# Phase-1 memory-query evacuation, spacing of memory-attention score units, and timing of the gate spills to DRAM

A Trainium2 kernel in Tile, reviewed for correctness before it was run.

## The reference

~~~python
import jax, jax.numpy as jnp
from jax import lax
import numpy as np
D_MODEL = 1024
BATCH = 1
SEQ = 2048
DEPTH = 1
GRID_W = 64
MEM_TOKENS = 256
MLSTM_HEADS = 4
MLSTM_QK_DIM = 64
MLSTM_V_DIM = 128
MLSTM_CHUNK = 64
MLSTM_CONV = 5
NA_HEADS = 8
NA_HEAD_DIM = 32
NA_WIN_ROWS = 8
NA_WIN_COLS = 16
MEM_HEADS = 4
MEM_HEAD_DIM = 64
N_BRANCH = 3
D_FF = 4 * D_MODEL
EPS = 1e-6
MLSTM_QK_W = MLSTM_HEADS * MLSTM_QK_DIM
MLSTM_V_W = MLSTM_HEADS * MLSTM_V_DIM
NA_W = NA_HEADS * NA_HEAD_DIM
MEM_W = MEM_HEADS * MEM_HEAD_DIM
IN_SPLITS = (2 * MLSTM_QK_W, MLSTM_V_W, MLSTM_V_W, 2 * MLSTM_HEADS, 2 * MLSTM_HEADS,
             3 * NA_W, MEM_W, N_BRANCH * D_MODEL)
D_IN = sum(IN_SPLITS)
kernel_name = 'hybrid_mlstm_natten_memxattn_block'
def rmsnorm(x, g):
    xf = x.astype(jnp.float32)
    y = xf * lax.rsqrt(jnp.mean(xf * xf, axis=-1, keepdims=True) + EPS)
    return (y * g.astype(jnp.float32)).astype(x.dtype)
def short_conv(x, w, b):
    c = x.shape[-1]
    y = lax.conv_general_dilated(
        x, w[:, None, :].astype(x.dtype), window_strides=(1,),
        padding=[(MLSTM_CONV // 2, MLSTM_CONV // 2)],
        dimension_numbers=('NWC', 'WIO', 'NWC'), feature_group_count=c)
    return y + b.astype(x.dtype)
def _mlstm_chunk_step(carry, inp):
    c_st, n_st, m_st = carry
    q, k, v, ig, lf = inp
    L = q.shape[-2]
    tril = jnp.tril(jnp.ones((L, L), dtype=bool))
    b = jnp.cumsum(lf, axis=-1)
    d_log = jnp.where(tril, b[..., :, None] - b[..., None, :] + ig[..., None, :], -jnp.inf)
    inter = b + m_st[..., None]
    m_t = jnp.maximum(inter, jnp.max(d_log, axis=-1))
    s = jnp.einsum('bhtd,bhsd->bhts', q, k) * jnp.exp(d_log - m_t[..., None])
    w_inter = jnp.exp(inter - m_t)
    num = (jnp.einsum('bhts,bhsv->bhtv', s, v)
           + w_inter[..., None] * jnp.einsum('bhvd,bhtd->bhtv', c_st, q))
    den = jnp.sum(s, axis=-1) + w_inter * jnp.einsum('bhd,bhtd->bht', n_st, q)
    h = num / jnp.maximum(jnp.abs(den), jnp.exp(-m_t))[..., None]
    b_last = b[..., -1]
    w_log = b_last[..., None] - b + ig
    m_new = jnp.maximum(b_last + m_st, jnp.max(w_log, axis=-1))
    decay = jnp.exp(b_last + m_st - m_new)
    ws = jnp.exp(w_log - m_new[..., None])
    c_new = decay[..., None, None] * c_st + jnp.einsum('bhs,bhsv,bhsd->bhvd', ws, v, k)
    n_new = decay[..., None] * n_st + jnp.einsum('bhs,bhsd->bhd', ws, k)
    return (c_new, n_new, m_new), h
def mlstm_chunkwise(q, k, v, ig, lf):
    bsz, s, nh, dk = q.shape
    dv = v.shape[-1]
    nc = s // MLSTM_CHUNK
    def chunks(a):
        a = a.reshape((bsz, nc, MLSTM_CHUNK, nh) + a.shape[3:])
        return jnp.swapaxes(jnp.moveaxis(a, 1, 0), 2, 3)
    init = (jnp.zeros((bsz, nh, dv, dk), jnp.float32),
            jnp.zeros((bsz, nh, dk), jnp.float32),
            jnp.full((bsz, nh), -jnp.inf, jnp.float32))
    _, hs = lax.scan(_mlstm_chunk_step, init,
                     (chunks(q), chunks(k), chunks(v), chunks(ig), chunks(lf)))
    return jnp.swapaxes(jnp.moveaxis(hs, 0, 1), 2, 3).reshape(bsz, s, nh, dv)
def neighbourhood_attention(q, k, v, rpb):
    bsz, s, nh, dh = q.shape
    rows = s // GRID_W
    win_r = min(NA_WIN_ROWS, rows)
    grid = lambda a: a.reshape(bsz, rows, GRID_W, nh, dh)
    qg, kg, vg = grid(q), grid(k), grid(v)
    row_start = jnp.clip(jnp.arange(rows) - win_r // 2, 0, rows - win_r)
    cols = jnp.arange(GRID_W)
    col_idx = (jnp.clip(cols - NA_WIN_COLS // 2, 0, GRID_W - NA_WIN_COLS)[:, None]
               + jnp.arange(NA_WIN_COLS))
    col_off = col_idx - cols[:, None] + (NA_WIN_COLS - 1)
    def one_row(r):
        rs = row_start[r]
        q_row = lax.dynamic_index_in_dim(qg, r, axis=1, keepdims=False)
        k_win = lax.dynamic_slice_in_dim(kg, rs, win_r, axis=1)[:, :, col_idx]
        v_win = lax.dynamic_slice_in_dim(vg, rs, win_r, axis=1)[:, :, col_idx]
        row_off = rs + jnp.arange(win_r) - r + (NA_WIN_ROWS - 1)
        bias = rpb[:, row_off[None, :, None], col_off[:, None, :]]
        sc = (jnp.einsum('bchd,bicjhd->bhcij', q_row, k_win).astype(jnp.float32)
              + bias.astype(jnp.float32)[None])
        p = jax.nn.softmax(sc.reshape(bsz, nh, GRID_W, win_r * NA_WIN_COLS), axis=-1)
        p = p.reshape(sc.shape).astype(v.dtype)
        return jnp.einsum('bhcij,bicjhd->bchd', p, v_win)
    out = lax.map(one_row, jnp.arange(rows))
    return jnp.moveaxis(out, 0, 1).reshape(bsz, s, nh * dh)
def memory_cross_attention(q, mem_n, w_mem_kv, g_mem_q, g_mem_k):
    bsz, s, _ = q.shape
    m = mem_n.shape[1]
    k, v = jnp.split(mem_n @ w_mem_kv, 2, axis=-1)
    q = rmsnorm(q.reshape(bsz, s, MEM_HEADS, MEM_HEAD_DIM), g_mem_q) * (MEM_HEAD_DIM ** -0.5)
    k = rmsnorm(k.reshape(bsz, m, MEM_HEADS, MEM_HEAD_DIM), g_mem_k)
    v = v.reshape(bsz, m, MEM_HEADS, MEM_HEAD_DIM)
    sc = jnp.einsum('bshd,bmhd->bhsm', q, k).astype(jnp.float32)
    p = jax.nn.softmax(sc, axis=-1).astype(v.dtype)
    return jnp.einsum('bhsm,bmhd->bshd', p, v).reshape(bsz, s, MEM_W)
def hybrid_layer(x, mem, g_mix, w_in, conv_w, conv_b, b_igate, b_fgate, g_mlstm, w_proj_mlstm,
                 g_na_q, g_na_k, rpb, w_proj_na, g_mem, w_mem_kv, g_mem_q, g_mem_k,
                 w_proj_mem, w_out, g_ffn, w_up, w_down):
    bsz, s, _ = x.shape
    h = rmsnorm(x, g_mix)
    z = h @ w_in
    split_idx = np.cumsum(np.array(IN_SPLITS))[:-1]
    qk_m, v_m, o_m, i_pre, f_pre, qkv_na, q_mem, gate_pre = jnp.split(z, split_idx, axis=-1)
    qk_m = jax.nn.silu(short_conv(qk_m, conv_w, conv_b))
    q_m, k_m = jnp.split(qk_m, 2, axis=-1)
    q_m = q_m.reshape(bsz, s, MLSTM_HEADS, MLSTM_QK_DIM).astype(jnp.float32) * (MLSTM_QK_DIM ** -0.5)
    k_m = k_m.reshape(bsz, s, MLSTM_HEADS, MLSTM_QK_DIM).astype(jnp.float32)
    vv = v_m.reshape(bsz, s, MLSTM_HEADS, MLSTM_V_DIM).astype(jnp.float32)
    i_log = i_pre.reshape(bsz, s, 2, MLSTM_HEADS).astype(jnp.float32) + b_igate.astype(jnp.float32)
    f_log = jax.nn.log_sigmoid(f_pre.reshape(bsz, s, 2, MLSTM_HEADS).astype(jnp.float32)
                               + b_fgate.astype(jnp.float32))
    flip = lambda a: jnp.flip(a, axis=1)
    h_fwd = mlstm_chunkwise(q_m, k_m, vv, i_log[:, :, 0], f_log[:, :, 0])
    h_bwd = flip(mlstm_chunkwise(flip(q_m), flip(k_m), flip(vv),
                                 flip(i_log[:, :, 1]), flip(f_log[:, :, 1])))
    h_m = rmsnorm(h_fwd + h_bwd, g_mlstm.reshape(MLSTM_HEADS, MLSTM_V_DIM))
    h_m = (h_m.reshape(bsz, s, MLSTM_V_W) * jax.nn.sigmoid(o_m.astype(jnp.float32))).astype(x.dtype)
    q_na, k_na, v_na = jnp.split(qkv_na.reshape(bsz, s, 3, NA_HEADS, NA_HEAD_DIM), 3, axis=2)
    q_na = rmsnorm(q_na[:, :, 0], g_na_q) * (NA_HEAD_DIM ** -0.5)
    k_na = rmsnorm(k_na[:, :, 0], g_na_k)
    h_na = neighbourhood_attention(q_na, k_na, v_na[:, :, 0], rpb)
    h_mem = memory_cross_attention(q_mem, rmsnorm(mem, g_mem), w_mem_kv, g_mem_q, g_mem_k)
    gates = jax.nn.sigmoid(gate_pre).reshape(bsz, s, N_BRANCH, D_MODEL)
    y = (gates[:, :, 0] * (h_m @ w_proj_mlstm)
         + gates[:, :, 1] * (h_na @ w_proj_na)
         + gates[:, :, 2] * (h_mem @ w_proj_mem))
    x = x + y @ w_out
    u = rmsnorm(x, g_ffn) @ w_up
    return x + jnp.square(jax.nn.relu(u)) @ w_down
def setup_inputs(seed: int = 0) -> dict:
    key = jax.random.key(seed)
    ks = jax.random.split(key, 24)
    nrm = lambda k, shape, scale: jax.random.normal(k, shape, jnp.float32) * scale
    gain = lambda k, shape: 1.0 + 0.1 * jax.random.normal(k, shape, jnp.float32)
    L = DEPTH
    f_bias = (jnp.linspace(3.0, 6.0, MLSTM_HEADS, dtype=jnp.float32)[None, None, :]
              + nrm(ks[8], (L, 2, MLSTM_HEADS), 0.1))
    return {
        'x': nrm(ks[0], (BATCH, SEQ, D_MODEL), 1.0),
        'mem': nrm(ks[1], (BATCH, MEM_TOKENS, D_MODEL), 1.0),
        'g_mix': gain(ks[2], (L, D_MODEL)),
        'w_in': nrm(ks[3], (L, D_MODEL, D_IN), D_MODEL ** -0.5),
        'conv_w': nrm(ks[4], (L, MLSTM_CONV, 2 * MLSTM_QK_W), MLSTM_CONV ** -0.5),
        'conv_b': nrm(ks[5], (L, 2 * MLSTM_QK_W), 0.02),
        'b_igate': nrm(ks[6], (L, 2, MLSTM_HEADS), 0.1),
        'b_fgate': f_bias,
        'g_mlstm': gain(ks[7], (L, MLSTM_V_W)),
        'w_proj_mlstm': nrm(ks[9], (L, MLSTM_V_W, D_MODEL), MLSTM_V_W ** -0.5),
        'g_na_q': gain(ks[10], (L, NA_HEAD_DIM)),
        'g_na_k': gain(ks[11], (L, NA_HEAD_DIM)),
        'rpb': nrm(ks[12], (L, NA_HEADS, 2 * NA_WIN_ROWS - 1, 2 * NA_WIN_COLS - 1), 0.1),
        'w_proj_na': nrm(ks[13], (L, NA_W, D_MODEL), NA_W ** -0.5),
        'g_mem': gain(ks[14], (L, D_MODEL)),
        'w_mem_kv': nrm(ks[15], (L, D_MODEL, 2 * MEM_W), D_MODEL ** -0.5),
        'g_mem_q': gain(ks[16], (L, MEM_HEAD_DIM)),
        'g_mem_k': gain(ks[17], (L, MEM_HEAD_DIM)),
        'w_proj_mem': nrm(ks[18], (L, MEM_W, D_MODEL), MEM_W ** -0.5),
        'w_out': nrm(ks[19], (L, D_MODEL, D_MODEL), D_MODEL ** -0.5),
        'g_ffn': gain(ks[20], (L, D_MODEL)),
        'w_up': nrm(ks[21], (L, D_MODEL, D_FF), D_MODEL ** -0.5),
        'w_down': nrm(ks[22], (L, D_FF, D_MODEL), D_FF ** -0.5),
    }
def reference(x, mem, g_mix, w_in, conv_w, conv_b, b_igate, b_fgate, g_mlstm, w_proj_mlstm,
              g_na_q, g_na_k, rpb, w_proj_na, g_mem, w_mem_kv, g_mem_q, g_mem_k,
              w_proj_mem, w_out, g_ffn, w_up, w_down):
    for l in range(DEPTH):
        x = hybrid_layer(x, mem, g_mix[l], w_in[l], conv_w[l], conv_b[l], b_igate[l], b_fgate[l],
                         g_mlstm[l], w_proj_mlstm[l], g_na_q[l], g_na_k[l], rpb[l], w_proj_na[l],
                         g_mem[l], w_mem_kv[l], g_mem_q[l], g_mem_k[l], w_proj_mem[l], w_out[l],
                         g_ffn[l], w_up[l], w_down[l])
    return x
_drawn_inputs = setup_inputs
def setup_inputs(seed=0):
    import zlib
    import numpy as np
    out = dict(_drawn_inputs(seed))
    spreads = {}
    factors = {'conv_b': 32.004,
     'b_igate': 64.0,
     'g_na_q': 6.629,
     'g_na_k': 6.582,
     'rpb': 28.737,
     'g_mem': 6.754,
     'g_mem_q': 8.0,
     'g_mem_k': 8.0,
     'g_mlstm': 7.255}
    for name, (base, spread) in spreads.items():
        noise = np.random.default_rng([zlib.crc32(name.encode()), seed]).standard_normal(out[name].shape)
        drawn = base * np.exp(spread * noise) if base else spread * noise
        out[name] = __import__('jax').numpy.asarray(drawn.astype(out[name].dtype))
    for name, factor in factors.items():
        out[name] = (out[name] * factor).astype(out[name].dtype)
    return out
~~~

## The kernel before

This version passed the check below.

Parts that the change does not touch are left out, as marked.

~~~python
import contextlib
import functools
import numpy as np
import concourse.bass as bass
from concourse import mybir
F32 = mybir.dt.float32
F32R = mybir.dt.float32r
BF16 = mybir.dt.bfloat16
AF = mybir.ActivationFunctionType
ALU = mybir.AluOpType
AX = mybir.AxisListType
PSUM = bass.MemoryType.PSUM
DRAM = bass.MemoryType.DRAM
D = 1024
S = 2048
TB = 512
LOW, LATER, LATER_A, SOON = 100, 60, 60, 40
START_2, ROWS_2 = 20, 8
ALONE = 6
CUT = 384
PAD = 256
EV = {1: 2, 2: 2, 3: 8}
XT = 2
PREP_V = 2
RMS_0, MEM_LOAD = 2, 2
NA_LATER, NA_VALUES = 5, 3
NAB = 4
LATER_3 = 4
STORE = 'sync'
WSP, WRAW, AHEAD = 5, 3, 5
NB = S // TB
SCRATCH = 1024
EPS = 1e-6
NEG = -1e30
FF = 4096
ROWS, GW = 32, 64
GATES_1, GATES_2 = [2, 3], [1, 0]
SPILL = [0, 1]
NA_RATE = {0: 1, 1: 1, 2: 1, 3: 2}
def units(g):
# ... lines 41 to 49 left out
    return dict(w_mem_kv=tok(g["w_mem_kv"]), naqk=tok(win[:, 1552:2064]), qk=ch(win[:, 0:512]),
                v=tok(win[:, 512:1024]),
                gate=ch(win[:, 2576:5648]), o=tok(win[:, 1024:1536]),
                proj=ch(np.concatenate([g["w_proj_mlstm"], g["w_proj_na"], g["w_proj_mem"]])),
                w_out=ch(g["w_out"]), up=ch(g["w_up"]), down=tok(g["w_down"]), navm=navm(win))
# ... lines 55 to 61 left out
    return out
class Body:
    def __init__(self, tc, a):
        self.tc, self.nc, self.a = tc, tc.nc, a
        self.n = 0
        self.later, self.ahead = LATER, AHEAD
        self.streams, self.qkq, self.memq, self.aux_end = [], [], [], False
        self.na_ready, self.na_end, self.na_rate, self.tk = [], False, 1, 0
        self.na_v, self.na_vfree, self.scored = [], 2, False
        self.jobs, self.out, self.split = [], (), ()
        self.wplan, self.wready = self.plan(), []
    def t(self, tag, shape, bufs, dt=F32):
        self.n += 1
        return self.p_a.tile(list(shape), dt, name=f"{tag}_{self.n}", tag=tag, bufs=bufs)
    def ev(self):
        return self.t("ev", [128, 512], self.ev_bufs)
    def store(self, dst, src):
        getattr(self.nc, STORE).dma_start(dst, src)
    def ps(self, tag, shape=(128, 512)):
        self.n += 1
        return self.p_ps.tile(list(shape), F32, name=f"{tag}_{self.n}", tag=tag, padded_shape=[128, 512] if len(shape) == 2 else None)
    def tick(self):
        f = self.jobs.pop(0) if self.jobs else None
        if f:
            f()
        with self.queued(self.out):
            for g in list(self.streams):
                try:
                    next(g)
                except StopIteration:
                    self.streams.remove(g)
        self.tk = (self.tk + 1) % 4
    def drain(self):
        while self.streams:
            self.tick()
    def unit_stream(self, q, lanes):
        live = [None] * len(lanes)
        while q or any(live) or not self.aux_end:
            for i, ticks in enumerate(lanes):
                if self.tk not in ticks:
                    continue
                while live[i] or q:
                    live[i] = live[i] or q.pop(0)
                    try:
# ... lines 106 to 110 left out
    def plan(self):
# ... lines 112 to 114 left out
        for b in range(NB):
            for n in ("naqk", "qk") + ("w_mem_kv",) * (b == 0) + ("navm", "v"):
                out += u[n]
            if b in GATES_1:
                out += u["gate"]
            out += u["o"]
        out += u["gate"] + u["gate"][:ALONE]
        up = [(u["up"][j][0], u["up"][j + 1][0], "sums") for j in range(0, FF // 128, 2)]
        return out + (u["proj"] + u["w_out"] + up) * (NB // 2)
    def fetch(self, parts=1):
        nc = self.nc
        entry = self.wplan.pop(0)
        if len(entry) == 3:
            self.wready.append(self.fetch_sums(*entry[:2]))
            return
        i, nk = entry
        self.n += 1
        raw = self.p_w.tile([128, 1056], F32, name=f"wr_{self.n}", tag="wraw", bufs=WRAW)
        w = self.p_ws.tile([128, 2112], F32R, name=f"ws_{self.n}", tag="wsp", bufs=WSP)
# ... lines 134 to 144 left out
        for k0 in range(0, nk, nk // parts):
            ks = slice(k0, k0 + nk // parts)
            s = nc.scalar.activation(w[:, 0, ks], raw[:, ks], AF.Copy)
            v = nc.vector.tensor_tensor(w[:, 1, ks], raw[:, ks], w[:, 0, ks].bitcast(F32), ALU.subtract)
        self.split = s.ins, v.ins
        self.tc.cur_priority -= self.later
        self.wready.append(w)
    def fetch_sums(self, i0, i1):
        nc = self.nc
        raw, ops = [], {}
        for i in (i0, i1):
            self.n += 1
            r = self.p_w.tile([128, 1056], F32, name=f"wr_{self.n}", tag="wraw", bufs=WRAW)[:, :1024]
# ... lines 158 to 160 left out
        for names in (("a11", "s2"), ("s1", "s3"), ("a12", "a22"), ("s4",)):
            self.n += 1
            w = self.p_ws.tile([128, 2112], F32R, name=f"ws_{self.n}", tag="wsp", bufs=WSP)
# ... lines 164 to 184 left out
    def take(self, n=4):
        size = lambda: sum(4 if isinstance(w, dict) else 1 for w in self.wready)
        while (len(self.wready) < n or size() < n + self.ahead) and self.wplan:
            self.fetch()
        w, self.wready = self.wready[:n], self.wready[n:]
        return w
    def mm3(self, out, lhs, rhs, first, last, more=False):
        mm = self.nc.tensor.matmul
        if more:
            mm = functools.partial(mm, skip_group_check=True)
        mm(out, lhs[0], rhs[0], start=first, stop=False)
        mm(out, lhs[0], rhs[1], start=False, stop=False)
        mm(out, lhs[1], rhs[0], start=False, stop=last)
    def run(self):
        tc = self.tc
        with tc.tile_pool(name="ws", bufs=1) as self.p_ws, \
             tc.tile_pool(name="h", bufs=1) as self.p_h, \
             tc.tile_pool(name="w", bufs=1) as self.p_w, \
             tc.tile_pool(name="c", bufs=1) as self.p_c, \
             tc.tile_pool(name="dr", bufs=1, space=DRAM) as self.p_d:
            self.pad(self.p_ws, 128)
            with tc.manual_schedule(engines={mybir.EngineType.PE}):
                self.phases()
    def pad(self, pool, n):
        self.n += 1
        self.nc.vector.memset(pool.tile([128, n // 4], F32, name=f"pad_{self.n}"), 0.0)
    def psum(self, fn, **bufs):
        with self.tc.tile_pool(name="ps" + fn.__name__, bufs=1, space=PSUM) as pool:
            self.p_ps = PsPool(pool, bufs)
            fn()
    def phases(self):
# ... lines 216 to 218 left out
        with tc.tile_pool(name="x", bufs=1) as self.p_x, \
             tc.tile_pool(name="p1", bufs=1) as self.p_a:
            self.ev_bufs = EV[1]
            self.psum(self.phase_1, mm=2, tr=3, mx=3)
        with tc.tile_pool(name="b", bufs=1) as self.p_b:
            self.pad(self.p_b, PAD)
            with tc.tile_pool(name="p2", bufs=1) as self.p_a:
                self.ev_bufs = EV[2]
                self.psum(self.phase_2, mm=2, pn=2, mx=4)
            with tc.tile_pool(name="p3", bufs=1) as self.p_a:
                self.ev_bufs = EV[3]
                self.psum(self.phase_3, mm=8)
    def consts(self):
        nc, a = self.nc, self.a
        ct = lambda name, shape, dt=F32: self.p_c.tile(shape, dt, name=name)
        self.ident = ct("ident", [128, 128])
        nc.vector.memset(self.ident, 0.0)
        nc.gpsimd.affine_select(out=self.ident, in_=self.ident, compare_op=ALU.not_equal, fill=1.0,
                                base=0, pattern=[[-1, 128]], channel_multiplier=1)
        self.ones = ct("ones", [128, 128])
        nc.vector.memset(self.ones, 1.0)
        self.mhalf = ct("mhalf", [128, 16])
        nc.vector.memset(self.mhalf, -0.5)
        self.gbc = ct("gbc", [128, D])
    def scratch(self):
        d = lambda name, shape, dt=F32: self.p_d.tile(shape, dt, name=name)
        self.scr = dict(
            qk=d("s_qk", [128, 4, S]),
            v=[d(f"s_v{b}", [TB, 512]) for b in range(NB)],
            og=[d(f"s_o{b}", [TB, 512]) for b in range(NB)],
            gate=[d(f"s_g{b}", [24, 128, TB]) for b in range(NB)],
            rb=d("s_rb", [128, TB]),
            qs=d("s_qs", [128, 8, 2, 2, 2, 128]),
            ks=d("s_ks", [128, 2, 2, S]),
# ... lines 253 to 269 left out
    def rstd(self, ss, n, tag, factor=1.0):
# ... lines 271 to 273 left out
        r = self.sm_pool(tag).tile([128, k], F32, name=f"rs_{self.n}", tag="rs" + tag, bufs=4)
# ... lines 275 to 277 left out
    def small(self, k, tag):
        self.n += 1
        return self.sm_pool(tag).tile([128, k], F32, name=f"sm_{self.n}", tag=f"sm{tag}{k}", bufs=9 if k < 16 else 6)
    def sm_pool(self, tag):
        return self.p_a if tag == "l" else self.p_c
    def phase_1(self):
        nc, a = self.nc, self.a
        p_a = self.p_a
        nc.scalar.activation(p_a.tile([128, 16], F32, name="warm"), self.mhalf, AF.Exp)
        self.xorder = [(b, t) for b in range(1, NB) for t in range(4)]
        self.xhs = []
        self.hT = self.p_h.tile([128, 2, 8, TB], F32R, name="hT", tag="hT", bufs=1)
        self.streams = [self.unit_stream(self.qkq, [(1, 3)]), self.unit_stream(self.memq, [(3,), (3,)]), self.na_stream()]
        w = self.first_loads()
        self.bif = p_a.tile([16, 1], F32, name="bif")
        nc.sync.dma_start(self.bif, a["b_if"])
        cw = p_a.tile([128, 4, 6], F32, name="cw")
        nc.sync.dma_start(cw, a["conv_wb"])
        self.cw = p_a.tile([128, 4, 6], F32, name="cws")
        nc.vector.tensor_scalar(self.cw[:, 0:2], cw[:, 0:2], 1.0 / 16, None, ALU.mult)
        nc.vector.tensor_scalar(self.cw[:, 2:4], cw[:, 2:4], 0.5, None, ALU.mult)
        self.nsb = [p_a.tile([128, 480], F32, name=f"nsb{i}") for i in range(3)]
        for x in self.nsb:
            nc.vector.memset(x, 0.0)
        self.halo = p_a.tile([128, 4, 4], F32, name="halo")
        nc.vector.memset(self.halo, 0.0)
        gna = p_a.tile([128, 2], F32, name="gna_raw")
        nc.sync.dma_start(gna, a["g_na"])
        self.gna = p_a.tile([128, 2], F32, name="gna")
# ... lines 307 to 309 left out
        for b in range(NB):
            self.na_rate = NA_RATE[b]
            self.block_a(b)
        self.aux_end = self.na_end = True
        self.drain()
    def prep_x(self):
        if self.xorder:
# ... lines 317 to 320 left out
            for k in range(8):
                nc.vector.scalar_tensor_tensor(xt[:, k], xt[:, k], self.gmix[:, k:k + 1], rb, ALU.mult, ALU.mult)
            self.xhs.append((xt, t))
    def trans_x(self, later=1):
        if self.xhs:
            xh, t = self.xhs.pop(0)
            self.jobs += [None] * (later - len(self.jobs) - 1)
            for g in range(2):
                self.jobs.append(lambda g=g: self.split_part(xh[:, 4 * g:4 * g + 4], self.hT, t, g))
    def split_part(self, p, dst, t, g):
        nc = self.nc
        hi = dst[:, 0, 4 * g:4 * g + 4, t * 128:(t + 1) * 128]
        lo = dst[:, 1, 4 * g:4 * g + 4, t * 128:(t + 1) * 128]
        nc.scalar.activation(hi, p, AF.Copy)
        nc.vector.tensor_tensor(lo, p, hi.bitcast(F32), ALU.subtract)
    def rms_x(self, b):
# ... lines 337 to 340 left out
        yield
        xs.append(load(1))
        for t in range(4):
            yield
            xt = xs[t]
            nc.scalar.activation(xt, xt, AF.Square, accum_out=ss[:, t:t + 1])
            if t < 2:
                xs.append(load(t + 2))
        yield
        r = self.rstd(ss, D, "x")
        yield
        self.rb = self.gbc[:, b % 2 * TB:(b % 2 + 1) * TB]
        dg = self.t("zna", [128, 512], 4).rearrange("p (t c) -> p t c", t=4)
        nc.vector.tensor_tensor(dg, self.ident.unsqueeze(1).to_broadcast([128, 4, 128]),
                                r.unsqueeze(2).to_broadcast([128, 4, 128]), ALU.mult)
        for _ in range(4):
            yield
        p = self.ps("tr")
        nc.tensor.matmul(p, self.ones, dg.rearrange("p t c -> p (t c)"), start=True, stop=True)
        nc.scalar.activation(self.rb, p, AF.Copy)
    def x_tile(self, src):
        self.n += 1
        xt = self.p_x.tile([128, D], F32, name=f"xt_{self.n}", tag="xt", bufs=XT)
        self.nc.sync.dma_start(xt, src)
        return xt
    def lhs_tok(self, hT, k, t):
        sl = slice(t * 128, (t + 1) * 128)
        return hT[:, 0, k, sl], hT[:, 1, k, sl]
    def tok_group(self, lhsT, w, t, cols=slice(0, 512), every=2):
        p = self.ps("mm")[:, :cols.stop - cols.start]
        for k in range(8):
            wk = w[k // 2]
            self.mm3(p, self.lhs_tok(lhsT, k, t), (wk[:, 0, k % 2, cols], wk[:, 1, k % 2, cols]), k == 0, k == 7)
            if k % every == every - 1:
                self.tick()
        return p
    def ch_group(self, w, rhs, cuts=(0, TB)):
        p = self.ps("mm")
        for c0, c1 in zip(cuts, cuts[1:]):
            for k in range(8):
                self.mm3(p[:, c0:c1], (w[:, 0, k], w[:, 1, k]), (rhs[:, 0, k, c0:c1], rhs[:, 1, k, c0:c1]), k == 0, k == 7)
                if k % 2 and c0 == 0:
                    self.tick()
        return p
    def block_a(self, b):
        nc, a = self.nc, self.a
        hT = self.hT
        rt = lambda t: self.r0[:, t:t + 1] if b == 0 else 1.0
        w = self.take(4) if b else ()
        for t in range(4) if b else ():
            if t == 0:
                self.trans_x()
            p = self.tok_group(hT, w, t)
            z = self.t("zna", [128, 512], 4)
            self.out = nc.scalar.activation(z, p, AF.Copy).ins,
            self.qkq.append(self.na_qk(b, t, z.rearrange("p (a b) -> p a b", b=32)))
        if b == 0:
            mem = self.mem_load()
# ... lines 399 to 401 left out
            self.jobs += [lambda: next(rms, None), None] * 8 + [lambda: next(rms, None)] * 5
        if b in SPILL:
            for k in range(8):
                self.jobs += [lambda k=k: self.store(self.scr["hT"][b][:, :, k], hT[:, :, k].bitcast(F32)), None]
        for c in range(4):
            self.conv(b, c, self.ch_group(self.take(1)[0], hT))
        if b == 0:
            self.mem_kv()
        w = self.take(4)
        zif = self.t("zif", [128, 4, 16], 1)
        for t in range(4):
            p = self.tok_group(hT, w, t, slice(0, 256), 4)
            s = self.ev()[:, 0:256]
            self.out = nc.scalar.activation(s, p, AF.Copy, scale=rt(t)).ins,
            for half in range(2):
                for r in range(2):
                    p0 = r * 64 + half * 24
                    self.store(self.scr["vna"][half, 8 * b + 2 * t + r], s[p0:p0 + 40])
            p = self.tok_group(hT, w, t, slice(256, 528), 4)
            z = self.t("zm", [128, 256], 4)
            v = nc.vector.tensor_scalar(z, p[:, 0:256], rt(t), None, ALU.mult) if b == 0 else nc.vector.tensor_copy(z, p[:, 0:256])
            self.out = v.ins, nc.scalar.activation(zif[:, t], p[:, 256:272], AF.Copy, scale=rt(t)).ins
            self.memq.append(self.mem_unit(b, t, z))
        for g in {0: [0], 1: [1, 2], 2: [3, 4], 3: [5, 6, 7]}[b]:
            self.na_ready.append(g)
        self.jobs += [None, None, lambda: self.if_rows(b, zif)]
        w, sums = self.take(4), None
        for t in range(4):
            if t == PREP_V and b + 1 < NB and b not in GATES_1:
                self.prep_x()
            p = self.tok_group(hT, w, t)
            s = self.ev()
            self.out = nc.scalar.activation(s, p, AF.Copy, scale=rt(t)).ins,
            self.store(self.scr["v"][b][t * 128:(t + 1) * 128], s)
            if b == NB - 1 and t % 2 == 0:
                sums = sums or self.sums_down(15)
                sums = next(sums, None) and sums
        if b in GATES_1:
            sums, qs = None, list(range(7)) if b + 1 < NB else list(range(7, 15))
            for j in range(24):
                if j == 22 and b + 1 < NB:
                    self.prep_x()
                self.gate(b, j)
                if j < 21 or b + 1 == NB:
                    if j % 3 != 2:
# ... lines 447 to 451 left out
        for t in range(4):
# ... lines 453 to 457 left out
            s = self.ev()
            self.out = nc.scalar.activation(s, p, AF.Tanh, scale=0.5 if b else self.r0[:, 4 + t:5 + t]).ins,
            nc.vector.scalar_tensor_tensor(s, s, 1.0, gml, ALU.add, ALU.mult)
            self.store(self.scr["og"][b][t * 128:(t + 1) * 128], s)
            if b == NB - 1:
                ts = slice(t * 128, (t + 1) * 128)
# ... lines 464 to 470 left out
    def sums_down(self, q):
        nc = self.nc
        r = [self.x_tile(self.a["w_units"][self.down[half * FF // 256 + q][0]]) for half in range(2)]
        yield True
        prio = self.tc.cur_priority
        self.tc.cur_priority = prio + LOW
        (b11, b21), (b12, b22) = ((x[:, 0:512], x[:, 512:1024]) for x in r)
        for out, x, y in ((b12, b12, b11), (b22, b22, b12), (b21, b21, b22), (b11, b22, b11)):
            nc.vector.tensor_tensor(out, x, y, ALU.subtract)
        for half in range(2):
            self.store(self.scr["t"][q // 2][:, half, :, q % 2], r[half].rearrange("p (n c) -> p n c", n=2))
        self.tc.cur_priority -= LOW
    def if_rows(self, b, zif):
        nc = self.nc
        p = self.ps("tr", (128, 4, 128))
        for t in range(4):
            nc.tensor.transpose(p[0:16, t], zif[:, t], self.ident)
        s = self.ev()
        nc.scalar.activation(s[0:16], p[0:16].rearrange("p a b -> p (a b)"), AF.Identity, bias=self.bif)
        for j, name in enumerate(("ig", "fg")):
            self.store(self.scr[name][:, b * TB:(b + 1) * TB], s[8 * j:8 * j + 8])
    def gate(self, b, j, w=None, hT=None, cuts=(0, TB)):
        p = self.ch_group(w or self.take(1)[0], hT or self.hT, cuts)
        s = self.ev()
        if b == 0:
            self.out = self.nc.vector.tensor_tensor(s, p, self.rb, ALU.mult).ins,
            self.nc.scalar.activation(s, s, AF.Tanh, scale=0.5)
        else:
            self.out = self.nc.scalar.activation(s, p, AF.Tanh, scale=0.5).ins,
        self.store(self.scr["gate"][b][j], s)
    def late_gates(self, more):
        while self.gq and more():
            i, j, new, cuts = self.gq.pop(0)
            if new:
                self.gw, = self.take(1)
            self.gate(GATES_2[i], j, self.gw, self.h2[i], cuts)
    def phase_2(self):
        nc, a = self.nc, self.a
        hB = self.p_b.tile([128, 2, 8, TB], F32R, name="hB", tag="B", bufs=1)
# ... lines 510 to 519 left out
        whole = (0, TB)
        self.gq = [(0, j, True, whole) for j in range(ALONE)]
        self.gq[0] = (0, 0, True, (0, CUT, TB))
        for j in range(ALONE, 24):
            self.gq += [(0, j, True, whole), (1, j, False, whole)]
        self.gq += [(1, j, True, whole) for j in range(ALONE)]
        self.late_gates(lambda: self.streams)
        self.drain()
    def ml_stream(self):
# ... lines 529 to 537 left out
        d = 0
        while any(dirs) or any(live[0]) or any(live[1]):
            c = dirs[d].pop(0) if dirs[d] else None
            if slot % 8 == 3 and slot < 24:
# ... lines 542 to 554 left out
    def conv(self, b, c, p):
        nc = self.nc
        last = b == NB - 1
        n = TB + 2 if last else TB
        self.n += 1
        z = self.p_a.tile([128, TB + 6], F32, name=f"cz_{self.n}", tag="cz", bufs=3)
        nc.vector.tensor_copy(z[:, 0:4], self.halo[:, c])
        if b == 0:
            self.out = nc.vector.tensor_tensor(z[:, 4:4 + TB], p, self.rb0, ALU.mult).ins,
        else:
            self.out = nc.scalar.activation(z[:, 4:4 + TB], p, AF.Copy).ins,
        if last:
            nc.vector.memset(z[:, 4 + TB:], 0.0)
        else:
# ... lines 569 to 571 left out
        y = self.p_a.tile([128, TB + 2], F32, name=f"cy_{self.n}", tag="cy", bufs=2)[:, :n]
# ... lines 573 to 575 left out
        th = self.p_a.tile([128, TB + 2], F32, name=f"ct_{self.n}", tag="cy", bufs=2)[:, :n]
        nc.scalar.activation(th, y, AF.Tanh, scale=8.0 if c < 2 else 1.0)
        nc.vector.scalar_tensor_tensor(y, th, 1.0, y, ALU.add, ALU.mult)
        j0 = 2 if b == 0 else 0
        t0 = b * TB - 2
        self.store(self.scr["qk"][:, c, t0 + j0:t0 + n], y[:, j0:n])
        self.tc.cur_priority -= LOW
    def ml_consts(self):
        nc, p = self.nc, self.p_a
        t = lambda name, shape, dt=F32: p.tile(shape, dt, name=name)
# ... lines 586 to 596 left out
    def row(self, tag, shape, bufs=2):
        self.n += 1
        return self.p_a.tile(list(shape), F32, name=f"{tag}_{self.n}", tag=tag, bufs=bufs)
# ... lines 600 to 602 left out
    def ml_logsig(self):
# ... lines 604 to 607 left out
        nc.scalar.activation(e, f, AF.Abs)
        nc.scalar.activation(e, e, AF.Exp, scale=-1.0)
        nc.vector.tensor_scalar(u, e, 1.0, None, ALU.add)
        nc.scalar.activation(l, u, AF.Ln)
        nc.vector.scalar_tensor_tensor(u, u, -1.0, e, ALU.add, ALU.subtract)
        nc.scalar.activation(e, l, AF.Exp, scale=-1.0)
        nc.vector.tensor_tensor(u, u, e, ALU.mult)
        nc.vector.tensor_tensor(l, l, u, ALU.subtract)
        nc.vector.scalar_tensor_tensor(l, f, 0.0, l, ALU.min, ALU.subtract)
        self.store(view(self.scr["lf"]), l)
    def ml_rows(self, n):
        nc = self.nc
# ... lines 620 to 669 left out
    def ml_chunk(self, d, c):
# ... lines 671 to 676 left out
        R = self.rows[d, b]
# ... lines 678 to 742 left out
        C = self.state[d]
# ... lines 744 to 893 left out
    def na_load_qk(self, g, hg, kr0, nr):
        nc = self.nc
        q = self.p_a.tile([96, 4, 256], F32R, name=f"naq{g}_{hg}", tag="naq", bufs=2)
        k = self.p_a.tile([96, 4, 11 * 64], F32R, name=f"nak{g}_{hg}", tag="nak", bufs=2)
# ... lines 898 to 916 left out
    def na_load_v(self):
# ... lines 918 to 924 left out
        vt = self.p_a.tile([120, 4, 128], F32, name=f"nav{g}_{hg}_{half}", tag="nav", bufs=2)
# ... lines 926 to 930 left out
    def na_bias(self, u, h):
        bias = self.p_a.tile([128, 440], F32, name=f"nab{u['g']}_{u['hg']}_{u['half']}_{h}", tag="nab", bufs=NAB)
# ... lines 933 to 967 left out
    def na_values(self, u):
# ... lines 969 to 971 left out
        for j, (r0, n) in enumerate(kts):
            for h in range(4):
                nc.tensor.matmul(po[h * 32:(h + 1) * 32], u["vt"][:n * 40, j, h * 32:(h + 1) * 32], pts[h][:n * 40, j],
                                 start=j == 0, stop=j == len(kts) - 1, tile_position=(0, h * 32))
        self.na_vfree += 1
# ... lines 977 to 981 left out
        if half == 1:
            self.store(self.scr["hna"][:, :, hg, g * 256:(g + 1) * 256], ho.bitcast(F32))
    def first_loads(self):
        nc, a, p_a = self.nc, self.a, self.p_a
        warm = self.ps("mx")
        for _ in range(9):
            nc.tensor.matmul(warm[:, 0:128], self.ones, self.ones, start=True, stop=True)
        self.gmix = p_a.tile([128, 8], F32, name="gmix")
        nc.scalar.dma_start(self.gmix, a["gT_mix"])
        xs = [p_a.tile([128, 4 * 704], F32, name=f"xs{i}", tag="nak", bufs=2)[:, :2 * D].rearrange("p (t c) -> p t c", t=2) for i in range(2)]
        src = [a["xT"][2 * i:2 * i + 2].rearrange("t p c -> p t c") for i in range(2)]
        def split(i, k):
            hi, lo = (self.hT[:, l, k, i * 256:i * 256 + 256].rearrange("p (t c) -> p t c", t=2) for l in range(2))
            x, g = xs[i][:, :, k * 128:(k + 1) * 128], self.gmix[:, k:k + 1]
            nc.scalar.activation(hi, x, AF.Copy, scale=g)
            nc.vector.scalar_tensor_tensor(lo, x, g, hi.bitcast(F32), ALU.mult, ALU.subtract)
        later, self.later = self.later, 0
# ... lines 999 to 1012 left out
        for t in range(4):
            self.n += 1
            x = self.x_tile(a["x"][t * 128:t * 128 + 128]) if t < 2 else p_a.tile([128, D], F32, name=f"xr{t}", tag="naq", bufs=2)
            if t > 1:
                nc.sync.dma_start(x, a["x"][t * 128:t * 128 + 128])
            self.xr.append(x)
        for k in range(8):
            split(1, k)
        w = self.take(4)
        gq = p_a.tile([128, 2], F32, name="gmqk_raw")
        nc.sync.dma_start(gq, a["g_mem_qk"])
        self.gmqk = p_a.tile([128, 2], F32, name="gmqk")
        nc.vector.tensor_scalar(self.gmqk[:, 0:1], gq[:, 0:1], 0.125, None, ALU.mult)
        nc.vector.tensor_copy(self.gmqk[:, 1:2], gq[:, 1:2])
        self.gmem = p_a.tile([128, 8], F32, name="gmem")
        nc.sync.dma_start(self.gmem, a["g_mem"])
        self.mk = p_a.tile([128, 2, 2, 256], F32R, name="mk")
        self.mv = p_a.tile([128, 2, 256], F32, name="mv")
        self.r0 = p_a.tile([128, 8], F32, name="r0")
        return w
    def first_rms(self):
# ... lines 1034 to 1043 left out
        dg = self.ev().rearrange("p (t c) -> p t c", t=4)
        nc.vector.tensor_tensor(dg, self.ident.unsqueeze(1).to_broadcast([128, 4, 128]),
                                r.unsqueeze(2).to_broadcast([128, 4, 128]), ALU.mult)
        for _ in range(7):
            yield
        p = self.ps("tr")
        nc.tensor.matmul(p, self.ones, dg.rearrange("p t c -> p (t c)"), start=True, stop=True)
        nc.scalar.activation(self.rb0, p, AF.Copy)
        self.store(self.scr["rb"], self.rb0)
    def first_tiles(self, w):
        nc, hT = self.nc, self.hT
        rms = self.first_rms()
        self.jobs += [None] * RMS_0 + [lambda: next(rms, None)] * 13
        zs = [self.t("zna", [128, 512], 4) for _ in range(4)]
        unit = lambda t: self.qkq.append(self.na_qk(0, t, zs[t].rearrange("p (a b) -> p a b", b=32)))
        ps = [self.ps("mx") for _ in range(2)]
        for k in range(8):
# ... lines 1061 to 1063 left out
            self.tick()
        self.out = tuple(nc.scalar.activation(z, p, AF.Copy).ins for z, p in zip(zs, ps))
        for t in (2, 3):
            p = self.tok_group(hT, w, t)
            self.out = nc.scalar.activation(zs[t], p, AF.Copy).ins,
            unit(t - 2)
        unit(2)
        unit(3)
    def mem_load(self):
        nc, a, p_a = self.nc, self.a, self.p_a
        raw = [p_a.tile([128, D], F32, name=f"memT{i}", tag="naq", bufs=2) for i in range(2)]
# ... lines 1075 to 1078 left out
        self.memT = [p_a.tile([128, 4 * 704], F32R, name=f"memh{i}", tag="nak", bufs=2)[:, :2 * D].rearrange("p (k t) -> p k t", k=8)
# ... lines 1080 to 1082 left out
        for k in range(8):
            x, g = raw[k // 4][:, k % 4 * 256:k % 4 * 256 + 256], self.gmem[:, k:k + 1]
            hi, lo = (m[:, k] for m in self.memT)
            nc.scalar.activation(hi, x, AF.Copy, scale=g)
            nc.vector.scalar_tensor_tensor(lo, x, g, hi.bitcast(F32), ALU.mult, ALU.subtract)
            yield
# ... lines 1089 to 1092 left out
    def mem_kv(self):
        nc = self.nc
        w = self.take(4)
        ps = [self.ps("mx") for _ in range(2)]
        for k in range(8):
            wk = w[k // 2]
            for t in range(2):
                ts = slice(t * 128, (t + 1) * 128)
                self.mm3(ps[t], tuple(m[:, k, ts] for m in self.memT), (wk[:, 0, k % 2], wk[:, 1, k % 2]), k == 0, k == 7)
            self.tick()
        out = []
        for t, p in enumerate(ps):
            z = self.t("zm", [128, 256], 4)
            out.append(nc.scalar.activation(z, p[:, 0:256], AF.Copy).ins)
            out.append(nc.vector.tensor_copy(self.mv[:, t], p[:, 256:512]).ins)
            self.memq.append(self.mem_keys(t, z, self.rm[:, t:t + 1]))
        self.out = tuple(out)
    def mem_keys(self, t, z, rm):
        nc = self.nc
        nc.vector.tensor_scalar(z, z, rm, None, ALU.mult)
        nc.vector.tensor_scalar(self.mv[:, t], self.mv[:, t], rm, None, ALU.mult)
        yield from self.mem_norm(z)
# ... lines 1115 to 1117 left out
    def mem_norm(self, z):
# ... lines 1119 to 1126 left out
        nc.gpsimd.tensor_tensor(z4, z4, r.unsqueeze(2).to_broadcast([128, 4, 64]), ALU.mult)
    def mem_trans(self, z, dst, g):
        nc = self.nc
        pt = self.ps("tr", (128, 4, 128))[:, 0:2]
        for p in range(2):
            nc.tensor.transpose(pt[:, p], z[:, p * 128:(p + 1) * 128], self.ident)
        nc.scalar.activation(dst[:, 0], pt, AF.Copy, scale=g)
        nc.vector.scalar_tensor_tensor(dst[:, 1], pt, g, dst[:, 0].bitcast(F32), ALU.mult, ALU.subtract)
    def mem_unit(self, b, t, z):
        nc = self.nc
        yield from self.mem_norm(z)
        yield
        q = self.t("mq", [128, 2, 2, 128], 2, F32R)
        self.mem_trans(z, q, self.gmqk[:, 0:1])
        yield
        es = []
        self.scored = True
        psc = [self.ps("mx", (128, 2, 256)) for _ in range(2)]
        for p in range(2):
            for i, (lq, lk) in enumerate(((0, 0), (0, 1), (1, 0))):
                for j in range(2):
                    js = slice(j * 64, j * 64 + 64)
                    nc.tensor.matmul(psc[j][:, p], q[js, lq, p], self.mk[js, lk, p], start=i == 0, stop=i == 2)
        nms, sms = ([self.small(2, "m") for _ in range(2)] for _ in range(2))
        for nm, pj in zip(nms, psc):
            nc.vector.tensor_reduce(nm, pj, AX.X, ALU.max, negate=True)
        for nm, sm, pj in zip(nms, sms, psc):
            e = self.t("me", [128, 2, 256], 4)
            for p in range(2):
                nc.scalar.activation(e[:, p], pj[:, p], AF.Exp, bias=nm[:, p:p + 1], accum_out=sm[:, p:p + 1])
            es.append(e)
        for e, sm in zip(es, sms):
            rs = self.small(2, "m")
# ... lines 1160 to 1164 left out
        for e in es:
            tp = self.ps("tr", (128, 4, 128))
            for p in range(2):
                for kt in range(2):
                    nc.tensor.transpose(tp[:, 2 * p + kt], e[:, p, kt * 128:(kt + 1) * 128], self.ident)
            pT = self.t("mpT", [128, 4, 128], 4)
            nc.scalar.activation(pT, tp, AF.Copy)
            ptp.append(pT)
            yield
        po = self.ps("mx", (128, 4, 128))
        for p in range(2):
            for kt in range(2):
                for j in range(2):
                    h = 2 * p + j
                    nc.tensor.matmul(po[j * 64:(j + 1) * 64, p], self.mv[:, kt, h * 64:(h + 1) * 64], ptp[j][:, 2 * p + kt],
                                     start=kt == 0, stop=kt == 1, tile_position=(0, j * 64))
        ho = self.t("mho", [128, 2, 2, 128], 1, F32R)
        nc.scalar.activation(ho[:, 0], po[:, 0:2], AF.Copy)
        nc.vector.tensor_tensor(ho[:, 1], po[:, 0:2], ho[:, 0].bitcast(F32), ALU.subtract)
        t0 = b * TB + t * 128
        self.store(self.scr["hmem"][:, :, :, t0:t0 + 128], ho.bitcast(F32))
    def phase_3(self):
        nc, a = self.nc, self.a
        X = self.p_a.tile([128, 5, 2, 4, TB], F32R, name="X")
# ... lines 1189 to 1191 left out
        self.gffn = self.p_a.tile([128, 8], F32, name="gffn")
# ... lines 1193 to 1195 left out
        nc.sync.dma_start(self.gffn, a["gT_ffn"])
        self.late_gates(lambda: True)
        B = self.p_b.tile([128, 2, 2, 4, TB], F32R, name="B", tag="B", bufs=1)
        self.X.update(b21=B[:, 0], t4=B[:, 1])
        for i in range(0, NB, 2):
            pair = order[i:i + 2]
            if i:
                self.hT = self.p_h.tile([128, 2, 8, TB], F32R, name="yT", tag="hT", bufs=1)
# ... lines 1204 to 1223 left out
    def merge(self, pair, mix, yT):
        nc = self.nc
        for ns in ((0, 1, 2), (3,), (4,), (5,), (6,), (7,)):
            ws = self.take(len(ns))
            for j, n, w in [(j, n, w) for j in range(2) for n, w in zip(ns, ws)]:
                b, acc = pair[j], None
                for br, ks in enumerate((range(0, 4), range(4, 6), range(6, 8))):
                    g = self.ev()
                    nc.sync.dma_start(g, self.scr["gate"][b][br * 8 + n])
                    p = self.ps("mm")
                    for k in ks:
                        self.mm3(p, (w[:, 0, k], w[:, 1, k]), (mix[j][0][:, k], mix[j][1][:, k]), k == ks[0], k == ks[-1])
# ... lines 1236 to 1242 left out
                hi, lo = (y[:, n] for y in yT[j])
                nc.scalar.activation(hi, acc, AF.Copy, scale=0.5)
                nc.vector.scalar_tensor_tensor(lo, acc, 0.5, hi.bitcast(F32), ALU.mult, ALU.subtract)
    def out_proj(self, pair, yT):
        nc, a = self.nc, self.a
        kept = {}
        for half in range(2):
            ws = self.take(4)
            for k, j in [(k, j) for k in range(4) for j in range(2)] if not half else [(k, j) for j in range(2) for k in range(4)]:
                b, c, w = pair[j], 4 * half + k, ws[k]
                x = self.ev()
                nc.sync.dma_start(x, a["xC"][c, :, b * TB:(b + 1) * TB])
                p = self.ps("mm")
                for n in range(8):
                    self.mm3(p, (w[:, 0, n], w[:, 1, n]), (yT[j][0][:, n], yT[j][1][:, n]), n == 0, n == 7)
# ... lines 1258 to 1262 left out
                self.tc.cur_priority += SOON
                self.store(self.scr["x2"][b][c], x)
                sq = self.gbc[:, j * TB:(j + 1) * TB]
                if c == 0:
# ... lines 1267 to 1279 left out
    def operands(self, x, half, j, k, kept):
# ... lines 1281 to 1284 left out
        stt = nc.vector.scalar_tensor_tensor
        def split(n, src, scale=None):
            if scale is None:
                nc.scalar.activation(part(n, 0), src, AF.Copy)
                nc.vector.tensor_tensor(part(n, 1), src, f32(n, 0), ALU.subtract)
            else:
                nc.scalar.activation(part(n, 0), src, AF.Copy, scale=scale)
                stt(part(n, 1), src, scale, f32(n, 0), ALU.mult, ALU.subtract)
        def less(src, n, scale=None):
            e = self.ev()
            if scale is None:
# ... lines 1296 to 1315 left out
    def up_tiles(self, i):
        u = self.p_h.tile([128, 8192], F32, name=f"u{i}", tag="hT", bufs=1)
# ... lines 1318 to 1361 left out
    def mlp_down(self, i, pair, then):
        nc = self.nc
        S, T, B = (lambda n: ("s", n)), (lambda h, n: ("t", h, n)), (lambda h, n: ("b", h, n))
# ... lines 1365 to 1367 left out
        acc = self.p_h.tile([128, 4, 4, 512], F32, name=f"acc{i}", tag="hT", bufs=1)
# ... lines 1369 to 1374 left out
        def fetch():
# ... lines 1376 to 1384 left out
            else:
                self.n += 1
                raws[1] = self.p_w.tile([128, 1056], F32, name=f"wr_{self.n}", tag="wraw", bufs=WRAW)[:, :1024].rearrange("p (u c) -> p u c", u=2)
# ... lines 1388 to 1443 left out
class PsPool:
    def __init__(self, pool, bufs):
        self.pool, self.bufs = pool, bufs
    def tile(self, shape, dt, name, tag, padded_shape=None):
# ... lines 1448 to 1450 left out
        t = self.pool.tile([128, 512], dt, name=name, tag=tag, bufs=self.bufs[tag])
# ... lines 1452 to 1472 left out
def layout(inp):
# ... lines 1474 to 1481 left out
    return dict(
# ... lines 1483 to 1486 left out
        g_na=np.stack([np.tile(g["g_na_q"], 4), np.tile(g["g_na_k"], 4)], axis=1),
        g_mem_qk=np.stack([np.tile(g["g_mem_q"], 2), np.tile(g["g_mem_k"], 2)], axis=1),
        rpb=_rpb_layout(g["rpb"]))
def kernel(**inputs):
# ... lines 1491 to 1495 left out
    for k, v in layout({k: np.asarray(v) for k, v in inputs.items()}).items():
        v = np.ascontiguousarray(v)
        arrays[f"in_{k}_dram"] = v
        a[k] = nc.dram_tensor(f"in_{k}_dram", v.shape, mybir.dt.from_np(v.dtype), kind="ExternalInput").ap()
    a["out"] = nc.dram_tensor("out_0_dram", (D, S), F32, kind="ExternalOutput").ap()
# ... lines 1501 to 1505 left out
~~~

## The change

The change smooths the traffic around the tensor engine. Gate tiles are no longer stored as soon as they are computed: the store is queued and issued in the middle of the next matmul group, tied to that group's matmul by a scheduling edge. The memory query and the i/f gate columns leave PSUM in one ScalarE copy into a 272-wide tile, instead of one copy on each of two engines. Two memory-attention units may no longer issue their scores in the same tick, and a small pad shifts the pools allocated after the constants.

~~~diff
--- before.py
+++ after.py
@@ -17,9 +17,9 @@
 LOW, LATER, LATER_A, SOON = 100, 60, 60, 40
 START_2, ROWS_2 = 20, 8
 ALONE = 6
 CUT = 384
-PAD = 256
+PAD, PAD_C = 256, 288
 EV = {1: 2, 2: 2, 3: 8}
 XT = 2
 PREP_V = 2
 RMS_0, MEM_LOAD = 2, 2
@@ -67,8 +67,9 @@
         self.later, self.ahead = LATER, AHEAD
         self.streams, self.qkq, self.memq, self.aux_end = [], [], [], False
         self.na_ready, self.na_end, self.na_rate, self.tk = [], False, 1, 0
         self.na_v, self.na_vfree, self.scored = [], 2, False
+        self.ticks, self.mem_at, self.held = 0, -1, []
         self.jobs, self.out, self.split = [], (), ()
         self.wplan, self.wready = self.plan(), []
     def t(self, tag, shape, bufs, dt=F32):
         self.n += 1
@@ -76,8 +77,14 @@
     def ev(self):
         return self.t("ev", [128, 512], self.ev_bufs)
     def store(self, dst, src):
         getattr(self.nc, STORE).dma_start(dst, src)
+    def stores(self):
+        for dst, src in self.held:
+            ins = getattr(self.nc, STORE).dma_start(dst, src).ins
+            self.tc.add_manual_dep(ins, self.last.name, mybir.DependencyInfo(
+                mybir.DependencyClass.NoSync, mybir.DependencyReason.DATA), reason="stores")
+        self.held = []
     def ps(self, tag, shape=(128, 512)):
         self.n += 1
         return self.p_ps.tile(list(shape), F32, name=f"{tag}_{self.n}", tag=tag, padded_shape=[128, 512] if len(shape) == 2 else None)
     def tick(self):
@@ -90,8 +97,9 @@
                     next(g)
                 except StopIteration:
                     self.streams.remove(g)
         self.tk = (self.tk + 1) % 4
+        self.ticks += 1
     def drain(self):
         while self.streams:
             self.tick()
     def unit_stream(self, q, lanes):
@@ -193,9 +201,9 @@
         if more:
             mm = functools.partial(mm, skip_group_check=True)
         mm(out, lhs[0], rhs[0], start=first, stop=False)
         mm(out, lhs[0], rhs[1], start=False, stop=False)
-        mm(out, lhs[1], rhs[0], start=False, stop=last)
+        self.last = mm(out, lhs[1], rhs[0], start=False, stop=last).ins
     def run(self):
         tc = self.tc
         with tc.tile_pool(name="ws", bufs=1) as self.p_ws, \
              tc.tile_pool(name="h", bufs=1) as self.p_h, \
@@ -239,8 +247,9 @@
         nc.vector.memset(self.ones, 1.0)
         self.mhalf = ct("mhalf", [128, 16])
         nc.vector.memset(self.mhalf, -0.5)
         self.gbc = ct("gbc", [128, D])
+        self.pad(self.p_c, PAD_C)
     def scratch(self):
         d = lambda name, shape, dt=F32: self.p_d.tile(shape, dt, name=name)
         self.scr = dict(
             qk=d("s_qk", [128, 4, S]),
@@ -370,8 +379,10 @@
         p = self.ps("mm")[:, :cols.stop - cols.start]
         for k in range(8):
             wk = w[k // 2]
             self.mm3(p, self.lhs_tok(lhsT, k, t), (wk[:, 0, k % 2, cols], wk[:, 1, k % 2, cols]), k == 0, k == 7)
+            if k == 3:
+                self.stores()
             if k % every == every - 1:
                 self.tick()
         return p
     def ch_group(self, w, rhs, cuts=(0, TB)):
@@ -379,8 +390,10 @@
         for c0, c1 in zip(cuts, cuts[1:]):
             for k in range(8):
                 self.mm3(p[:, c0:c1], (w[:, 0, k], w[:, 1, k]), (rhs[:, 0, k, c0:c1], rhs[:, 1, k, c0:c1]), k == 0, k == 7)
                 if k % 2 and c0 == 0:
+                    if k == 3:
+                        self.stores()
                     self.tick()
         return p
     def block_a(self, b):
         nc, a = self.nc, self.a
@@ -407,9 +420,9 @@
             self.conv(b, c, self.ch_group(self.take(1)[0], hT))
         if b == 0:
             self.mem_kv()
         w = self.take(4)
-        zif = self.t("zif", [128, 4, 16], 1)
+        zif = []
         for t in range(4):
             p = self.tok_group(hT, w, t, slice(0, 256), 4)
             s = self.ev()[:, 0:256]
             self.out = nc.scalar.activation(s, p, AF.Copy, scale=rt(t)).ins,
@@ -417,12 +430,12 @@
                 for r in range(2):
                     p0 = r * 64 + half * 24
                     self.store(self.scr["vna"][half, 8 * b + 2 * t + r], s[p0:p0 + 40])
             p = self.tok_group(hT, w, t, slice(256, 528), 4)
-            z = self.t("zm", [128, 256], 4)
-            v = nc.vector.tensor_scalar(z, p[:, 0:256], rt(t), None, ALU.mult) if b == 0 else nc.vector.tensor_copy(z, p[:, 0:256])
-            self.out = v.ins, nc.scalar.activation(zif[:, t], p[:, 256:272], AF.Copy, scale=rt(t)).ins
-            self.memq.append(self.mem_unit(b, t, z))
+            z = self.t("zm", [128, 272], 4)
+            self.out = nc.scalar.activation(z, p, AF.Copy, scale=rt(t)).ins,
+            zif.append(z[:, 256:272])
+            self.memq.append(self.mem_unit(b, t, z[:, 0:256]))
         for g in {0: [0], 1: [1, 2], 2: [3, 4], 3: [5, 6, 7]}[b]:
             self.na_ready.append(g)
         self.jobs += [None, None, lambda: self.if_rows(b, zif)]
         w, sums = self.take(4), None
@@ -483,9 +496,9 @@
     def if_rows(self, b, zif):
         nc = self.nc
         p = self.ps("tr", (128, 4, 128))
         for t in range(4):
-            nc.tensor.transpose(p[0:16, t], zif[:, t], self.ident)
+            nc.tensor.transpose(p[0:16, t], zif[t], self.ident)
         s = self.ev()
         nc.scalar.activation(s[0:16], p[0:16].rearrange("p a b -> p (a b)"), AF.Identity, bias=self.bif)
         for j, name in enumerate(("ig", "fg")):
             self.store(self.scr[name][:, b * TB:(b + 1) * TB], s[8 * j:8 * j + 8])
@@ -496,9 +509,9 @@
             self.out = self.nc.vector.tensor_tensor(s, p, self.rb, ALU.mult).ins,
             self.nc.scalar.activation(s, s, AF.Tanh, scale=0.5)
         else:
             self.out = self.nc.scalar.activation(s, p, AF.Tanh, scale=0.5).ins,
-        self.store(self.scr["gate"][b][j], s)
+        self.held.append((self.scr["gate"][b][j], s))
     def late_gates(self, more):
         while self.gq and more():
             i, j, new, cuts = self.gq.pop(0)
             if new:
@@ -1101,9 +1114,9 @@
                 self.mm3(ps[t], tuple(m[:, k, ts] for m in self.memT), (wk[:, 0, k % 2], wk[:, 1, k % 2]), k == 0, k == 7)
             self.tick()
         out = []
         for t, p in enumerate(ps):
-            z = self.t("zm", [128, 256], 4)
+            z = self.t("zm", [128, 272], 4)[:, 0:256]
             out.append(nc.scalar.activation(z, p[:, 0:256], AF.Copy).ins)
             out.append(nc.vector.tensor_copy(self.mv[:, t], p[:, 256:512]).ins)
             self.memq.append(self.mem_keys(t, z, self.rm[:, t:t + 1]))
         self.out = tuple(out)
@@ -1138,10 +1151,12 @@
         yield
         q = self.t("mq", [128, 2, 2, 128], 2, F32R)
         self.mem_trans(z, q, self.gmqk[:, 0:1])
         yield
+        while self.mem_at == self.ticks:
+            yield
         es = []
-        self.scored = True
+        self.scored, self.mem_at = True, self.ticks
         psc = [self.ps("mx", (128, 2, 256)) for _ in range(2)]
         for p in range(2):
             for i, (lq, lk) in enumerate(((0, 0), (0, 1), (1, 0))):
                 for j in range(2):
~~~

## The check

The check is the build for the chip, then a run in the instruction-level simulator with its race detector on. The run must end, and the outputs must be finite and agree with the reference within bounds. The ways it can end:

A. it passes
B. a data race: two accesses to the same memory (SBUF, PSUM or DRAM) that nothing orders, a PSUM bank conflict among them
C. a semaphore race: a wait that different increments can meet, or an increment or clear that is not ordered with a wait and can change what the wait sees
D. deadlock or hang: instructions wait on each other for ever, whether the build finds the cycle, the simulator stops, or the run times out
E. NaN or inf turns up in an output or on the way
F. wrong values: finite, but they differ from the reference by more than the check allows
G. a read of memory that was never written or still holds another tile's data, or an access out of bounds
H. the build refuses the kernel: no space, an operand or instruction that the hardware rules do not allow, or a check of the builder such as low-precision accumulation
I. the chip stops the program with an error

## The review, before the run

**Deferred gate stores (highest risk).** `gate()` used to end in `self.store(self.scr["gate"][b][j], s)`. It now ends in `self.held.append(...)`. The queue is emptied only by `stores()`. Its only callers are `tok_group` and `ch_group`, both at `k == 3`, so gate j reaches DRAM only if another such group follows it.

- Phase 1, blocks 2 and 3: 24 gates run, and each flushes the one before. The `o` projection follows, and its weights and `p` point to `tok_group`, which flushes gate 23. Safe.
- Phases 2 and 3: `self.gq` holds 6 + 2·18 + 6 = 48 entries. The last is `(1, 5, True, whole)`, which is block `GATES_2[1] = 0`, j = 5. After it, either `self.drain()` runs or phase 3 goes on after `late_gates(lambda: True)`.
- `merge` and `out_proj` call `self.mm3` directly on `self.ps("mm")`, never `ch_group`. Omitted code predates `stores()` and cannot call it directly. The up projection uses combined half-size weights, so it has no use for `ch_group` either.

48 late gates therefore produce 47 stores, and `scr["gate"][0][5]` is never written. `merge` loads it with `nc.sync.dma_start(g, self.scr["gate"][b][br * 8 + n])` at b = 0, br = 0, n = 5. That is a [128, 512] slab of scratch DRAM with no writer. No semaphore can help, because no producer exists. In the simulator the slab holds NaN, which would enter `acc`, then `yT`, then through `w_out` every channel of block 0's 512 tokens.

**Pool boundary.** Phase 2 also ends with one entry in `held`, whose source is an `ev` tile of pool "p2". If `gq` still has entries, the first phase-3 gate issues that store after "p2" has closed and "p3" covers its bytes. If Tile delays the release for the late reader, this works. If not, it is a builder refusal or a read of bytes taken over by another tile.

**`ev` slots, EV = 2.** Between a gate's write and its store there is one tick, at k = 1. One held tile plus one other fits in two slots. A third tile written in that tick would wait for one of the two slots, and the held tile's slot comes free only after a store placed behind a later PE matmul. In blocks 2 and 3 `if_rows` runs on the third tick after the `navm` loop, before the gates. No cycle is visible in the shown code.

**Manual dependency.** `self.last` is the matmul just traced at k = 3, so the edge points backwards in program order. NoSync adds no semaphore, and the data dependency from activation to DMA is still tracked.

**Merged evacuation.** `p` is 528 − 256 = 272 columns and `z` is [128, 272], so shapes agree. The ScalarE copy takes `rt(t)` as its scale, as the `zif` copy already did. `mem_unit` sees only `z[:, 0:256]`, so its in-place normalisation leaves columns 256:272 alone. Four `zm` slots hold four tiles until `if_rows`; the next block's tiles come after it. In block 0 the two `mem_keys` tiles are recycled as before. Safe.

**Score spacing.** `while self.mem_at == self.ticks: yield` ends because each tick increments `self.ticks`. The initial −1 never matches. At most one lane is delayed, to its next turn. No livelock.

**Space.** `zm` grows by 4·64 = 256 bytes per partition and the old `zif` tile gives back 256. `PAD_C` adds 288 bytes to a pool that lives through phase 3, where X, B, hT, weights and `ev` already take over 210 KiB. Omitted lines prevent an exact count; a small risk of refusal remains.

**Numerics.** The values are the same, only evacuated by another engine. No concern.

The place that deserves the least trust is the end of the `held` queue, after the last late gate. The doubt is whether the unwritten slab is reported as a read of unwritten memory or as NaN downstream.

Chances: A 7%, B 4%, C 1%, D 6%, E 29%, F 4%, G 37%, H 11%, I 1%.

Forecast: G.

## The result

The version produced NaN or inf.

~~~text
NonfiniteError: s_g0_94 has 65536 nan elements, 100%
~~~

## The repair

A later version passed the same check. Against the failing version:

~~~diff
--- before.py
+++ after.py
@@ -531,18 +531,19 @@
         self.ml_logsig()
         self.streams = [self.ml_stream()]
         whole = (0, TB)
         self.gq = [(0, j, True, whole) for j in range(ALONE)]
         self.gq[0] = (0, 0, True, (0, CUT, TB))
         for j in range(ALONE, 24):
             self.gq += [(0, j, True, whole), (1, j, False, whole)]
         self.gq += [(1, j, True, whole) for j in range(ALONE)]
         self.late_gates(lambda: self.streams)
+        self.stores()
         self.drain()
     def ml_stream(self):
         rows = self.ml_rows(0)
         for tick in range(START_2):
             if tick >= ROWS_2:
                 next(rows, None)
             yield
         slot = 0
         dirs = [list(range(16)), list(range(15, -1, -1))]
@@ -1204,18 +1205,19 @@
         self.X = {x: X[:, i] for i, x in enumerate(("b11", "t2", "t1", "t3", "b22"))}
         planes = lambda x: self.X[x].rearrange("p l k t -> p (l k) t")
         mix = [[planes("b11"), planes("t2")], [planes("t3"), planes("b22")]]
         self.gffn = self.p_a.tile([128, 8], F32, name="gffn")
         order = list(reversed(range(NB)))
         for j in range(2):
             self.load_mix(order[j], mix[j])
         nc.sync.dma_start(self.gffn, a["gT_ffn"])
         self.late_gates(lambda: True)
+        self.stores()
         B = self.p_b.tile([128, 2, 2, 4, TB], F32R, name="B", tag="B", bufs=1)
         self.X.update(b21=B[:, 0], t4=B[:, 1])
         for i in range(0, NB, 2):
             pair = order[i:i + 2]
             if i:
                 self.hT = self.p_h.tile([128, 2, 8, TB], F32R, name="yT", tag="hT", bufs=1)
             yT = [[planes("b21"), planes("t4")], [self.hT[:, l] for l in range(2)]]
             self.ahead = 4
             self.merge(pair, mix, yT)
~~~

## Which parts matter

Each of these was run through the same check:

- only the part of the repair at lines 540 to 540 (from `self.drain()`) of the failing version: produced NaN or inf, as before
- only the part of the repair at lines 1213 to 1213 (from `B = self.p_b.tile([128, 2, 2, 4, TB], F32R, name="B", tag="B", bufs=1)`) of the failing version: passed the check

## Why

**The fault.** `gate()` used to store its tile at once. The failing version only notes it: `self.held.append((self.scr["gate"][b][j], s))`. The noted stores are issued by `stores()`, and the printed code calls that only at `k == 3` inside `tok_group` and `ch_group`. A gate therefore reaches DRAM only when a later group of that kind is traced. The last late gate has none before its tile is read back.

**The count.** `phase_2` fills `self.gq` with 6 entries for the first block, 2·18 alternating entries, and 6 for the second block, 48 in all. The last is `(1, 5, True, whole)`. `GATES_2` is `[1, 0]`, so this is block 0, j = 5. Each gate's `ch_group` issues the store of the gate before it, and the last stays in `held`.

`phase_3` finishes the queue with `self.late_gates(lambda: True)` and goes on to `merge`. `merge` calls `self.mm3` directly, and its printed lines do not reach `stores()`. It loads `self.scr["gate"][b][br * 8 + n]`. The order is `reversed(range(NB))`, so block 0 is the second member of the second pair, and b = 0, br = 0, n = 5 reads the slab that nobody has written. The simulator fills unwritten memory with NaN.

**The message.** `s_g0_94 has 65536 nan elements, 100%` names the gate scratch of block 0. Its declared shape is `[24, 128, TB]`. 65536 is 128 × 512, exactly one of the 24 slabs, all NaN. That fits one missing store.

**The repair.** The `self.stores()` after `self.late_gates(lambda: True)` is the cure. It issues the last store before `merge` traces the load, so the slab has a producer and Tile can order the read behind it. That part alone passed the check. It is a real cure: the data now gets written.

The `self.stores()` before `self.drain()` in `phase_2` has nothing to do with this failure. Alone it left the NaN as before, because the last gate of the queue is traced after it. That also shows that the queue was not empty at the end of phase 2. What this line does is issue the last phase-2 store before the pool "p2" closes. Without it, that store waits for the first gate of phase 3, and the version with only the other line passed like that.

**Not settled.** The message does not print the slab's index; j = 5 comes from the queue. The meaning of the suffix `_94` is not shown. Block 0 is loaded only in the second pair's `merge`, and much of the code that runs for the first pair is left out; the all-NaN slab shows that none of it had flushed `held` by that load. Whether a left-out line does so afterwards is not shown, but such a store would come too late. Whether the phase-2 line is worth having for other schedules was not tested.

## On a chip

The fault would do harm on a chip too: by the code, no store to that slab comes before its load in `merge`, so the gate would be whatever that scratch DRAM held, and through `w_out` it would reach all channels of block 0's 512 tokens. What the scratch holds there is not shown, so the result could be finite and wrong with no error at all.

## The review in hindsight

The review named the cause, down to the slab: "48 late gates therefore produce 47 stores, and `scr["gate"][0][5]` is never written." It then chose G, where the result is E.

The two letters were left open in "The doubt is whether the unwritten slab is reported as a read of unwritten memory or as NaN downstream." Its own earlier sentence, "In the simulator the slab holds NaN", already leaned to E: memory never written is filled with NaN. The report came on the DRAM scratch itself, not downstream in `acc` or `yT`.

The secondary suspicions did not come true. The version built and ran as far as the load, and with the phase-3 flush alone it passed. That closes, for this check, the pool-boundary store, the two `ev` slots, the space taken by `PAD_C` and the score spacing.

## What to carry to other kernels

When a store is deferred and issued by the next piece of work, look for the last item: count the entries put in the queue against the flushes traced before the first reader. Put an explicit flush after the last producer and before that reader; a flush at an earlier boundary does not help, as the run with only the phase-2 line showed. Tile orders a read behind a write that is traced before it, but it cannot supply a write that was never issued.
